# A change to a kernel

A Trainium2 kernel in Tile. Each change is traced through the code before it is run; then its result is given, and at the end why.

## The inputs

From the reference program:

~~~python
D_MODEL = 2048
BATCH = 1
SEQ = 256
DEPTH = 1
LRU_WIDTH = D_MODEL // 2
LRU_HEADS = 8
LRU_BLOCK = LRU_WIDTH // LRU_HEADS
LRU_CONV = 4
LRU_C = 8.0
N_HEADS = 8
N_KV_HEADS = 2
GQA = N_HEADS // N_KV_HEADS
HEAD_DIM = (D_MODEL - LRU_WIDTH) // N_HEADS
ATTN_WIDTH = N_HEADS * HEAD_DIM
KV_WIDTH = N_KV_HEADS * HEAD_DIM
MIX_WIDTH = LRU_WIDTH + ATTN_WIDTH
N_BRANCH = 3
CMP_BLOCK = 32
CMP_STRIDE = 16
SEL_BLOCK = 64
N_SEL = 16
N_LOCAL_SEL = 2
WINDOW = 512
Q_BLOCK = 128
IN_WIDTH = 2 * LRU_WIDTH + ATTN_WIDTH + 6 * KV_WIDTH + N_BRANCH * N_HEADS
D_FF = 3 * D_MODEL
FFN_CONV = 3
EPS = 1e-6
NEG_INF = -1e30
FORCE_SCORE = 1e4
kernel_name = 'hymba_rglru_nsa_convffn_block'
~~~

The reference program's inputs, by name, type and shape:

~~~text
x: float32 [1, 256, 2048]
g_mix: float32 [1, 2048]
w_in: float32 [1, 2048, 4632]
lru_conv_w: float32 [1, 4, 1024]
lru_conv_b: float32 [1, 1024]
lru_wa: float32 [1, 8, 128, 128]
lru_ba: float32 [1, 1024]
lru_wx: float32 [1, 8, 128, 128]
lru_bx: float32 [1, 1024]
lru_lambda: float32 [1, 1024]
cmp_pe_k: float32 [1, 32, 128]
cmp_w1_k: float32 [1, 4096, 128]
cmp_b1_k: float32 [1, 128]
cmp_w2_k: float32 [1, 128, 128]
cmp_pe_v: float32 [1, 32, 128]
cmp_w1_v: float32 [1, 4096, 128]
cmp_b1_v: float32 [1, 128]
cmp_w2_v: float32 [1, 128, 128]
g_lru_out: float32 [1, 1024]
g_attn_out: float32 [1, 1024]
w_out: float32 [1, 2048, 2048]
g_ffn: float32 [1, 2048]
w_up: float32 [1, 2048, 12288]
ffn_conv_w: float32 [1, 3, 6144]
ffn_conv_b: float32 [1, 6144]
w_down: float32 [1, 6144, 2048]
g_final: float32 [2048]
~~~

## The kernel

This version passes the check below. Parts that the changes do not touch are left out, as marked.

~~~python
from collections import deque
from contextlib import ExitStack
import concourse.bass as bass
import concourse.tile as tile
from concourse import mybir
from concourse._compat import with_exitstack
from concourse.masks import make_causal_mask, make_identity
F32 = mybir.dt.float32
F32R = mybir.dt.float32r
AF = mybir.ActivationFunctionType
OP = mybir.AluOpType
AX = mybir.AxisListType
P = 128
S = 256
NB = S // P
D = 2048
KT = D // P
LRU = 1024
HEADS = 8
KVH = 2
GQA = HEADS // KVH
FF = 3 * D
NC = 15
CB = 32
CS = 16
EPS = 1e-6
NEG = -1e30
QSCALE = 128 ** -0.5
LOAD = 2048
PART = 1024
LOOK_LOAD = 5
LOOK_SPLIT = 2
FF_CUT = 3
TILE_NS = 655
TAIL = 8
C_X, C_G, C_Q, C_KC, C_VC, C_KS, C_VS, C_KW, C_VW, C_BG = (
    0, 1024, 2048, 3072, 3328, 3584, 3840, 4096, 4352, 4608)
class Part:
    def __init__(self, load, k0, nk, cols, mm, post):
        self.load, self.k0, self.nk, self.cols = load, k0, nk, cols
        self.mm, self.post, self.pre = mm, post, None
        self.hi = self.lo = None
class Lane:
    def __init__(self):
        self.tasks, self.due = deque(), 0
    def add(self, task):
        self.tasks.append(task)
    def run(self, now):
        while self.tasks and self.due <= now:
            try:
                self.due = max(self.due, now - TILE_NS) + next(self.tasks[0])
            except StopIteration:
                self.tasks.popleft()
    def drain(self):
        for t in self.tasks:
            for _ in t:
                pass
        self.tasks.clear()
@with_exitstack
def hymba_block(ctx, tc, x, g_mix, w_in, lru_conv_w, lru_conv_b, lru_wa, lru_ba, lru_wx, lru_bx, lru_lambda,
# ... lines 61 to 63 left out
    PSUM = bass.MemoryType.PSUM
    pool = lambda name, bufs=1, **kw: ctx.enter_context(tc.tile_pool(name=name, bufs=bufs, **kw))
    cst = pool("cst")
    resp = pool("res")
    actx = pool("actx", KT // 4 * 2)
    acty = pool("acty", KT // 4 * 2)
    rawp = pool("raw", 3)
    hip = pool("hi", 4)
    lop = pool("lo", 4)
    sm = pool("sm", 2)
    ps_mm = pool("ps_mm", 2, space=PSUM)
    ps_s = pool("ps_s", 2, space=PSUM)
    ps_t = pool("ps_t", 2, space=PSUM)
    mm = nc.tensor.matmul
    tt = nc.vector.tensor_tensor
    stt = nc.vector.scalar_tensor_tensor
    ts = nc.vector.tensor_scalar
    act = nc.scalar.activation
    ident = cst.tile([P, P], F32, name="ident")
    make_identity(nc, ident)
    xr = resp.tile([P, NB, D], F32, name="xr")
    x3 = x[0].rearrange("(b p) c -> p b c", p=P)
    def load_x(cg):
        nc.sync.dma_start(xr[:, :, cg * 512:(cg + 1) * 512], x3[:, :, cg * 512:(cg + 1) * 512])
    gm_row = cst.tile([KT, P], F32, name="gm_row")
    load_x(0)
    nc.scalar.dma_start(gm_row, g_mix[0].rearrange("(k p) -> k p", p=P))
    warm = rawp.tile([P, LOAD], F32, name="raw")[:, :256]
    nc.vector.memset(warm, 0.0)
    wps = ps_s.tile([P, 512], F32, name="s")
    for _ in range(6):
        mm(wps[:, :256], lhsT=warm[:, :P], rhs=warm, start=True, stop=True)
    rows = cst.tile([98, P], F32, name="rows")
    frow = cst.tile([96, 2, P], F32, name="frow")
    perow = cst.tile([64, P], F32, name="perow")
    r128 = lambda v: v.rearrange("(k p) -> k p", p=P)
    def load_vectors():
        q = nc.gpsimd
        q.dma_start(perow[0:32], cmp_pe_k[0])
        q.dma_start(perow[32:64], cmp_pe_v[0])
        q.dma_start(rows[80:81], cmp_b1_k)
        q.dma_start(rows[81:82], cmp_b1_v)
        q.dma_start(rows[0:32], lru_conv_w[0].rearrange("t (k p) -> (t k) p", p=P))
        for r, v in ((32, lru_conv_b), (40, lru_ba), (48, lru_bx), (56, lru_lambda), (64, g_lru_out), (72, g_attn_out)):
            q.dma_start(rows[r:r + 8], r128(v[0]))
        q.dma_start(rows[82:98], r128(g_ffn[0]))
        q.dma_start(frow[:, 0], ffn_conv_w[0, 0:2].rearrange("t (k p) -> (t k) p", p=P))
        q.dma_start(frow[0:48, 1], r128(ffn_conv_w[0, 2]))
        q.dma_start(frow[48:96, 1], r128(ffn_conv_b[0]))
    load_vectors()
    ones = cst.tile([P, 1], F32, name="ones")
    nc.vector.memset(ones, 1.0)
    cmask = cst.tile([P, P], F32, name="cmask")
    make_causal_mask(nc, cmask, mask_val=NEG)
    cval = cst.tile([P, NB, NC], F32, name="cval")
    cneg = cst.tile([P, NB, NC], F32, name="cneg")
# ... lines 120 to 124 left out
    gm = cst.tile([P, KT], F32, name="gm")
    vec = cst.tile([P, 98], F32, name="vec")
    fvec = cst.tile([P, 2, 96], F32, name="fvec")
    pe = cst.tile([P, 64], F32, name="pe")
    cols = lambda dst, src, n: (lambda t: (nc.tensor.transpose(t[:, :n], src, ident[:n, :n]),
                                           nc.vector.tensor_copy(dst, t[:, :n])))(ps_t.tile([P, 512], F32, name="pt"))
# ... lines 131 to 133 left out
    g_lru = lambda t: vec[:, 64 + t:65 + t]
    g_att = lambda t: vec[:, 72 + t:73 + t]
# ... lines 136 to 138 left out
    def inv_sqrt(v, y):
        w = v.shape[-1]
        r = sm.tile([P, w], F32, name="rms_r")
        t = sm.tile([P, w], F32, name="rms_t")
# ... lines 143 to 150 left out
        tt(y, r, t, op=OP.mult)
    def inv_rms(total, n, name):
        v = sm.tile(total.shape, F32, name="rms_v")
        y = cst.tile(total.shape, F32, name=name)
        ts(v, total, 1.0 / n, EPS, op0=OP.mult, op1=OP.add)
        inv_sqrt(v, y)
        return y
    def across(rs, name):
        t = ps_t.tile([P, 512], F32, name="pt")
        for b in range(NB):
            mm(t[:, b * P:(b + 1) * P], lhsT=rs[:, b:b + 1].to_broadcast([P, P]), rhs=ident, start=True, stop=True)
        r = cst.tile([P, S], F32, name=name)
        nc.vector.tensor_copy(r, t[:, :S])
        return r
    def over_pair(r):
        return r.unsqueeze(1).to_broadcast([P, 2, S])
    def split_new(p, name):
        return p.tile([P, 4, S], F32R, name=name), p.tile([P, 4, S], F32R, name=name)
    def transpose_in(cg, g, dst):
        hi, lo = dst
        for pair in range(2):
            t = ps_t.tile([P, 512], F32, name="pt")
            for j in range(2):
                c = cg * 512 + (pair * 2 + j) * P
                for b in range(NB):
                    nc.tensor.transpose(t[:, j * S + b * P:j * S + (b + 1) * P], xr[:, b, c:c + P], ident)
            for j in range(2):
                i = pair * 2 + j
                gain = g(cg * 4 + i)
                src = t[:, j * S:(j + 1) * S]
                act(hi[:, i], src, AF.Copy, scale=gain)
                stt(lo[:, i], src, gain, hi[:, i].bitcast(F32), op0=OP.mult, op1=OP.subtract)
    junk = cst.tile([P, 512], mybir.dt.bfloat16, name="junk")
    def squares(dst, cg):
        for b in range(NB):
            act(junk, xr[:, b, cg * 512:(cg + 1) * 512], AF.Square, accum_out=dst[:, b, cg:cg + 1])
    parts = []
    lanes = {n: Lane() for n in ("x", "att", "lru", "gate")}
    def group(w, c0, ncols, kts, mm_fn, post, cuts=None, row0=0):
        part_k = PART // ncols
        load_k = LOAD // ncols // part_k * part_k
        cuts = cuts or [min(load_k, kts - k) for k in range(0, kts, load_k)]
        state, mine = {}, []
        for i, n in enumerate(cuts):
            k = sum(cuts[:i])
            src = w[row0 + k * P:row0 + (k + n) * P, c0:c0 + ncols].rearrange("(k p) c -> p k c", p=P)
            ld = {"src": src, "n": n, "cols": ncols, "k0": k, "tile": None, "room": None}
            for j in range(0, n, part_k):
                m = min(part_k, n - j)
                mine.append(Part(ld, k + j, m, ncols, (mm_fn, state, kts), post if k + j + m == kts else None))
        parts.extend(mine)
        return mine
    def emit_load(ld):
        size = ld["n"] * ld["cols"]
        room, at = ld["room"] or ({}, 0)
        t = room["t"] if at else rawp.tile([P, LOAD], F32, name="raw")
        room["t"] = t
        ld["tile"] = t[:, at:at + size].rearrange("p (k c) -> p k c", k=ld["n"])
        nc.sync.dma_start(ld["tile"], ld["src"])
    def emit_split(p):
        if p.pre:
            p.pre()
        i = p.k0 - p.load["k0"]
        src = p.load["tile"][:, i:i + p.nk].rearrange("p k c -> p (k c)")
        hi = hip.tile([P, PART], F32R, name="hi")
        lo = lop.tile([P, PART], F32R, name="lo")
        n = p.nk * p.cols
        act(hi[:, :n], src, AF.Copy)
        tt(lo[:, :n], src, hi[:, :n].bitcast(F32), op=OP.subtract)
        p.hi = hi[:, :n].rearrange("p (k c) -> p k c", k=p.nk)
        p.lo = lo[:, :n].rearrange("p (k c) -> p k c", k=p.nk)
    def run_stream():
        il = isp = 0
        now = 0
        for i, p in enumerate(parts):
# ... lines 226 to 235 left out
            for j in range(p.nk):
                fn(p, j, p.k0 + j, state, kts)
                now += TILE_NS * p.cols // 256
                if p.post and j == p.nk - 1:
                    p.post(state)
                for lane in lanes.values():
                    lane.run(now)
    on_load = {}
    def mm_weights_still(ah, al):
        def fn(p, j, k, st, kts):
            if k == 0:
                st["ps"] = ps_mm.tile([P, 2, 512], F32, name="mm")
            h, l = ah(k), al(k)
            for m in range(2):
                o = st["ps"][:, m, :S]
                wh, wl = p.hi[:, j, m * P:(m + 1) * P], p.lo[:, j, m * P:(m + 1) * P]
                mm(o, lhsT=wh, rhs=h, start=k == 0, stop=False)
                mm(o, lhsT=wh, rhs=l, start=False, stop=False)
                mm(o, lhsT=wl, rhs=h, start=False, stop=k == kts - 1)
        return fn
    def mm_weights_move(ah, al):
        def fn(p, j, k, st, kts):
            if k == 0:
                st["ps"] = ps_mm.tile([P, 2, 512], F32, name="mm")
            for b in range(NB):
                o = st["ps"][:, b, :p.cols]
                h, l = ah(k)[:, b * P:(b + 1) * P], al(k)[:, b * P:(b + 1) * P]
                mm(o, lhsT=h, rhs=p.hi[:, j], start=k == 0, stop=False)
                mm(o, lhsT=h, rhs=p.lo[:, j], start=False, stop=False)
                mm(o, lhsT=l, rhs=p.hi[:, j], start=False, stop=k == kts - 1)
        return fn
    xT = []
    xss = cst.tile([P, NB, 4], F32, name="xss")
    shared = {}
    def ready_x(cg):
        xT.append(split_new(actx, "ax"))
        transpose_in(cg, lambda k: gm[:, k:k + 1], xT[cg])
    def norm_x():
        for cg in range(4):
            squares(xss, cg)
            yield 2000
        cols(pe, perow, 64)
        cols(vec, rows, 98)
        tot = sm.tile([P, NB], F32, name="tot")
        nc.vector.tensor_reduce(tot, xss, axis=AX.X, op=OP.add)
        shared["rs"] = inv_rms(tot, D, "rs")
        yield 3000
        shared["rsb"] = across(shared["rs"], "rsb")
        rsq = cst.tile([P, S], F32, name="rsbq")
        nc.vector.tensor_scalar_mul(rsq, shared["rsb"], QSCALE)
        shared["rsbq"] = rsq
        rsh = cst.tile([P, NB], F32, name="rsh")
        nc.vector.tensor_scalar_mul(rsh, shared["rs"], 0.5)
        shared["rsh"] = rsh
        blocks(0)
        yield 1000
        blocks(1)
    xh = lambda k: xT[k // 4][0][:, k % 4]
    xl = lambda k: xT[k // 4][1][:, k % 4]
    still_x, move_x = mm_weights_still(xh, xl), mm_weights_move(xh, xl)
    mixctx = ExitStack()
    mix = mixctx.enter_context(tc.tile_pool(name="mix", bufs=1))
    kcat = mix.tile([P, KVH, 2, S], F32, name="kcat")
    vnat = [mix.tile([P, NB, 2, 256], F32R, name=f"vnat{i}") for i in range(2)]
    qT = mix.tile([P, HEADS, S], F32, name="qT")
    gates = mix.tile([P, NB, 24], F32, name="gates")
    kcmp = mix.tile([P, KVH * NC], F32, name="kcmp")
    vcmp = [mix.tile([NC, KVH, P], F32R, name=f"vcmp{i}") for i in range(2)]
    cmpctx = ExitStack()
    cmpp = cmpctx.enter_context(tc.tile_pool(name="cmpp", bufs=1))
    kvc = cmpp.tile([P, 2, KVH, S], F32, name="kvc")
    w2 = cmpp.tile([P, 2, P], F32, name="w2")
    kbs = [cmpp.tile([P, CB, 2, KVH * NC], F32R, name=f"kbs{i}") for i in range(2)]
    NST = 4 * KVH * NC
    def post_cmp_in(which):
        def post(st):
            nc.vector.tensor_copy(kvc[:, which], st["ps"][:, :, :S])
        return post
    def blocks(which):
        nc.gpsimd.tensor_tensor(kvc[:, which], kvc[:, which], over_pair(shared["rsb"]), op=OP.mult)
        src = kvc[:, which].rearrange("p v (n l) -> p l v n", l=CS)
        kb = cmpp.tile([P, CB, KVH * NC], F32, name="kb")
        dst = kb.rearrange("p l (v n) -> p l v n", v=KVH)
        for half in range(2):
            for v in range(KVH):
                off = pe[:, which * CB + half * CS:which * CB + (half + 1) * CS]
                nc.gpsimd.tensor_tensor(dst[:, half * CS:(half + 1) * CS, v], src[:, :, v, half:half + NC],
                                        off.unsqueeze(2).to_broadcast([P, CS, NC]), op=OP.add)
        act(kbs[which][:, :, 0], kb, AF.Copy)
        tt(kbs[which][:, :, 1], kb, kbs[which][:, :, 0].bitcast(F32), op=OP.subtract)
    def mm_cmp(which):
        def fn(p, j, k, st, kts):
            if k % 2:
                return
            if k == 0:
                st["ps"] = ps_s.tile([P, 512], F32, name="s")
            o = st["ps"][:NST, :2 * P]
            w = kbs[which][:, k:k + 2].rearrange("p l a n -> p (l a n)")
            for m, src in enumerate((p.hi, p.lo)):
                mm(o, lhsT=w, rhs=src[:, j:j + 2].rearrange("p k c -> p (k c)"), start=k == 0 and m == 0,
                   stop=k == kts - 2 and m == 1)
        return fn
    def post_cmp(which):
        n = KVH * NC
        def post(st):
            lanes["x"].add(finish_cmp(st["ps"]))
        def finish_cmp(ps):
            ho = cmpp.tile([NST, 2 * P], F32, name="ho")
            nc.vector.tensor_copy(ho, ps[:NST, :2 * P])
            yield 2000
            t = ps_t.tile([P, 512], F32, name="pt")
            nc.tensor.transpose(t[:, :NST], ho[:, P:], ident[:NST, :NST])
            nc.tensor.transpose(t[:, :NST // 2], ho[:NST // 2, :P], ident[:NST // 2, :NST // 2])
            h = cmpp.tile([P, n], F32, name="h")
            nc.vector.tensor_reduce(h, t[:, :NST].rearrange("p (a n) -> p n a", a=4), axis=AX.X, op=OP.add)
            hT = cmpp.tile([P, n], F32, name="hT")
            act(hT, h, AF.Gelu_apprx_tanh, bias=vec[:, 80 + which:81 + which])
            yield 4000
            t = ps_t.tile([P, 512], F32, name="pt")
# ... lines 355 to 357 left out
            else:
# ... lines 359 to 363 left out
                tt(vcmp[1], src, vcmp[0].bitcast(F32), op=OP.subtract)
                cmpctx.close()
                open_mixers()
        return post
    def post_keys(br):
        def post(st):
            tt(kcat[:, :, br], st["ps"][:, :, :S], over_pair(shared["rsb"]), op=OP.mult)
        return post
    def post_values(br):
        def post(st):
            for b in range(NB):
                src, rs = st["ps"][:, b, :256], shared["rs"][:, b:b + 1]
                act(vnat[0][:, b, br], src, AF.Copy, scale=rs)
                stt(vnat[1][:, b, br], src, rs, vnat[0][:, b, br].bitcast(F32), op0=OP.mult, op1=OP.subtract)
            if br == 1:
                for b in range(NB):
                    act(gates[:, b], st["ps"][:, b, 256:280], AF.Tanh, scale=shared["rsh"][:, b:b + 1])
                ts(gates, gates, 0.5, 0.5, op0=OP.mult, op1=OP.add)
        return post
    def post_q(i):
        def post(st):
            tt(qT[:, 2 * i:2 * i + 2], st["ps"][:, :, :S], over_pair(shared["rsbq"]), op=OP.mult)
            if i % 2 == 1:
                yA.append(split_new(acty, "ay"))
                for b in range(NB):
                    lanes["att"].add(attention(i // 2, b))
        return post
    yA, yL = [], []
    att_sq = cst.tile([P, S], F32, name="att_sq")
    late = {}
    def open_mixers():
        late["at"] = mixctx.enter_context(tc.tile_pool(name="at", bufs=1))
        late["lr"] = mixctx.enter_context(tc.tile_pool(name="lr", bufs=1))
        lam = vec[:, 56:64]
        t = [sm.tile([P, 8], F32, name=f"sp{i}") for i in range(4)]
        sp = cst.tile([P, 8], F32, name="sp")
# ... lines 400 to 403 left out
        tt(t[1], t[0], t[1], op=OP.mult)
        tt(t[2], t[1], t[1], op=OP.mult)
# ... lines 406 to 408 left out
        stt(t[3], t[3], 1.0, t[1], op0=OP.add, op1=OP.mult)
        ts(t[0], lam, -1.0, 0.0, op0=OP.mult, op1=OP.max)
        stt(sp, t[3], 2.0, t[0], op0=OP.mult, op1=OP.add)
        late["sp2"] = cst.tile([P, 8], F32, name="sp2")
        late["sp4n"] = cst.tile([P, 8], F32, name="sp4n")
        late["vh"] = cst.tile([P, 16], F32, name="vh")
        nc.vector.tensor_scalar_mul(late["sp2"], sp, 2.0)
        nc.vector.tensor_scalar_mul(late["sp4n"], sp, -4.0)
        nc.vector.tensor_scalar_mul(late["vh"], vec[:, 40:56], 0.5)
    def attention(g, b):
        at = late["at"]
        nk = b + 1
        qs = slice(b * P, (b + 1) * P)
        nm = sm.tile([P, GQA, 2], F32, name="nm")
        tot = sm.tile([P, GQA, 3], F32, name="at_tot")
        cf = sm.tile([P, GQA, 3], F32, name="cf")
        c = ps_s.tile([P, 512], F32, name="s")
# ... lines 426 to 428 left out
        pc = at.tile([P, GQA, NC], F32, name="pc")
        cm = sm.tile([P, GQA], F32, name="cm")
        tt(pc, c4, cneg[:, b].unsqueeze(1).to_broadcast([P, GQA, NC]), op=OP.add)
        nc.vector.tensor_reduce(cm, pc, axis=AX.X, op=OP.max)
        tt(pc, pc, cm.unsqueeze(2).to_broadcast([P, GQA, NC]), op=OP.subtract)
# ... lines 434 to 439 left out
        pr = at.tile([P, GQA, 2, S], F32, name="pr")
        for h0 in range(0, GQA, hpb):
            s = ps_s.tile([P, 512], F32, name="s")
# ... lines 443 to 461 left out
        o = ps_s.tile([P, 512], F32, name="s")
        steps = [(r, k) for r in range(2) for k in range(nk)] + [None]
        before = None
        def weigh(job, first, last):
            kp, p, v = job
            mm(o, lhsT=v[0], rhs=p[0][:kp], start=first, stop=False)
            mm(o, lhsT=v[0], rhs=p[1][:kp], start=False, stop=False)
            mm(o, lhsT=v[1], rhs=p[0][:kp], start=False, stop=last)
        for n, step in enumerate(steps):
            t = ps_t.tile([P, 512], F32, name="pt")
# ... lines 472 to 475 left out
            pT = [at.tile([P, 512], F32R, name=f"pT{n % 2}{i}") for i in range(2)]
            act(pT[0][:kp], t[:kp], AF.Copy)
            tt(pT[1][:kp], t[:kp], pT[0][:kp].bitcast(F32), op=OP.subtract)
            if before:
                weigh(before, n == 1, False)
            before = kp, pT, [v[:, step[1], step[0], g * P:(g + 1) * P] if step else c[:, g] for v, c in zip(vnat, vcmp)]
            yield 2000
        weigh(before, False, True)
        yield 900
        hi, lo = yA[g]
        sq = at.tile([P, 512], F32, name="sq")
        act(sq, o, AF.Square)
        for h in range(GQA):
            src = o[:, h * P:(h + 1) * P]
            gain = g_att(g * GQA + h)
            act(hi[:, h, qs], src, AF.Copy, scale=gain)
            stt(lo[:, h, qs], src, gain, hi[:, h, qs].bitcast(F32), op0=OP.mult, op1=OP.subtract)
        nc.gpsimd.tensor_tensor(sq[:, :256], sq[:, :256], sq[:, 256:], op=OP.add)
        nc.gpsimd.tensor_tensor(sq[:, :P], sq[:, :P], sq[:, P:256], op=OP.add)
        if g == 0:
            nc.gpsimd.tensor_copy(att_sq[:, qs], sq[:, :P])
        else:
            nc.gpsimd.tensor_tensor(att_sq[:, qs], att_sq[:, qs], sq[:, :P], op=OP.add)
        yield 1500
# ... lines 500 to 502 left out
    def channel_rms(sq, name):
        t = ps_t.tile([P, 512], F32, name="pt")
        for b in range(NB):
            mm(t[:, b:b + 1], lhsT=sq[:, b * P:(b + 1) * P], rhs=ones, start=True, stop=True)
        tot = sm.tile([P, NB], F32, name="tot")
        nc.vector.tensor_copy(tot, t[:, :NB])
        return inv_rms(tot, LRU, name)
    lru_sq = cst.tile([P, S], F32, name="lru_sq")
    hst = []
    def post_lru_x(i):
        def post(st):
            lr = late["lr"]
            xp = lr.tile([P, 2, S + 3], F32, name="xp")
            nc.gpsimd.memset(xp[:, :, 0:3], 0.0)
            tt(xp[:, :, 3:], st["ps"][:, :, :S], over_pair(shared["rsb"]), op=OP.mult)
            lanes["lru"].add(lru(i, xp))
        return post
    def lru(i, xp):
        lr = late["lr"]
        if i % 2 == 0:
            hst.append(acty.tile([P, 4, S], F32R, name="ay").bitcast(F32))
        u, r, it, e, s = (lr.tile([P, 2, S], F32, name=n) for n in ("u", "r", "it", "e", "s"))
        wg = lr.tile([P, 2, 2, P], F32, name="wg")
        nc.gpsimd.dma_start(wg[:, 0], lru_wa[0, 2 * i:2 * i + 2].rearrange("h p e -> p h e"))
        nc.gpsimd.dma_start(wg[:, 1], lru_wx[0, 2 * i:2 * i + 2].rearrange("h p e -> p h e"))
        for m in range(2):
            t = 2 * i + m
            nc.gpsimd.tensor_scalar(u[:, m], xp[:, m, 0:S], conv_w(0, t), conv_b(t), op0=OP.mult, op1=OP.add)
            for tap in range(1, 4):
                stt(u[:, m], xp[:, m, tap:tap + S], conv_w(tap, t), u[:, m], op0=OP.mult, op1=OP.add)
            yield 1500
        yield 700
        for m in range(2):
            t = 2 * i + m
            gp = ps_t.tile([P, 512], F32, name="pt")
            for j in range(2):
                mm(gp[:, j * S:(j + 1) * S], lhsT=wg[:, j, m], rhs=u[:, m], start=True, stop=True)
            act(r[:, m], gp[:, :S], AF.Tanh, scale=0.5, bias=late["vh"][:, t:t + 1])
            act(it[:, m], gp[:, S:], AF.Tanh, scale=0.5, bias=late["vh"][:, 8 + t:9 + t])
            act(e[:, m], r[:, m], AF.Exp, scale=late["sp4n"][:, t:t + 1], bias=late["sp4n"][:, t:t + 1])
            act(s[:, m], r[:, m], AF.Tanh, scale=late["sp2"][:, t:t + 1], bias=late["sp2"][:, t:t + 1])
            yield 1300
        f = lambda a: a.rearrange("p m s -> p (m s)")
        stt(f(e), f(e), 1.0, f(s), op0=OP.add, op1=OP.mult)
        nc.gpsimd.tensor_scalar(f(s), f(e), -1.0, 1.0, op0=OP.mult, op1=OP.add)
        stt(f(r), f(e), 2.0, f(e), op0=OP.subtract, op1=OP.mult)
        yield 1300
        stt(f(it), f(it), 1.0, f(u), op0=OP.add, op1=OP.mult)
        act(f(r), f(r), AF.Sqrt, scale=-0.25)
        tt(f(it), f(it), f(r), op=OP.mult)
        yield 1200
        for m in range(2):
            nc.vector.tensor_tensor_scan(hst[i // 2][:, (i % 2) * 2 + m], s[:, m], it[:, m], 0.0, op0=OP.mult, op1=OP.add)
        yield 700
    def post_lru_g(i):
        def post(st):
            gt = late["lr"].tile([P, 2, S], F32, name=f"gt{i % 2}")
            tt(gt, st["ps"][:, :, :S], over_pair(shared["rsb"]), op=OP.mult)
            lanes["gate"].add(lru_gate(i, gt))
        return post
    def lru_gate(i, gt):
        if i % 2 == 0:
            yL.append(split_new(acty, "ay") if i == 0 else split_new(actx, "ax"))
        hi, lo = yL[i // 2]
        f = lambda a: a.rearrange("p m s -> p (m s)")
        act(f(gt), f(gt), AF.Gelu_apprx_tanh)
        tt(gt, gt, hst[i // 2][:, (i % 2) * 2:(i % 2) * 2 + 2], op=OP.mult)
        yield 600
        for m in range(2):
            t, j = 2 * i + m, (i % 2) * 2 + m
            act(hi[:, j], gt[:, m], AF.Copy, scale=g_lru(t))
            stt(lo[:, j], gt[:, m], g_lru(t), hi[:, j].bitcast(F32), op0=OP.mult, op1=OP.subtract)
        yield 800
        for m in range(2):
            if i == 0 and m == 0:
                nc.gpsimd.tensor_tensor(lru_sq, gt[:, 0], gt[:, 0], op=OP.mult)
            else:
                nc.gpsimd.tensor_tensor(gt[:, m], gt[:, m], gt[:, m], op=OP.mult)
                nc.gpsimd.tensor_tensor(lru_sq, lru_sq, gt[:, m], op=OP.add)
        if i == 3:
            yield 8000
            shared["rsL"] = channel_rms(lru_sq, "rsL")
    hT = []
    hss = cst.tile([P, NB, 4], F32, name="hss")
    yh = lambda src: (lambda k: src[k // 4][0][:, k % 4])
    yl = lambda src: (lambda k: src[k // 4][1][:, k % 4])
    def post_out(kind, cg):
        def post(st):
            if cg == 0 and kind == 1:
                for lane in lanes.values():
                    lane.drain()
                mixctx.close()
            sl = slice(cg * 512, (cg + 1) * 512)
            for b in range(NB):
                stt(xr[:, b, sl], st["ps"][:, b], shared["rsL" if kind else "rsA"][:, b:b + 1], xr[:, b, sl], op0=OP.mult, op1=OP.add)
            if kind == 1:
                hT.append(split_new(actx, "ax"))
                transpose_in(cg, g_ff, hT[cg])
                squares(hss, cg)
                if cg == 3:
                    tot = sm.tile([P, NB], F32, name="tot")
                    nc.vector.tensor_reduce(tot, hss, axis=AX.X, op=OP.add)
                    shared["rsb2"] = across(inv_rms(tot, D, "rs2"), "rsb2")
                    cols(fvec[:, 0], frow[:, 0], 96)
                    cols(fvec[:, 1], frow[:, 1], 96)
                    late["ff"] = ctx.enter_context(tc.tile_pool(name="ff", bufs=2))
                    late["gf"] = pool("tail").tile([P, D], F32, name="gf")
                    nc.gpsimd.dma_start(late["gf"], bass.AP(tensor=g_final.tensor, offset=g_final.offset, ap=[[0, P], [1, D]]))
        return post
    FT = FF // P // FF_CUT
    aT = {}
    fss = cst.tile([P, NB, 4], F32, name="fss")
    def post_up_u(t0):
        def post(st):
            ff = late["ff"]
            up = ff.tile([P, 2, S + 2], F32, name="up")
            cv = ff.tile([P, 2, S], F32, name="cv")
            nc.gpsimd.memset(up[:, :, 0:2], 0.0)
            tt(up[:, :, 2:], st["ps"][:, :, :S], over_pair(shared["rsb2"]), op=OP.mult)
            for m in range(2):
                t = t0 + m
                ts(cv[:, m], up[:, m, 0:S], f_w(0, t), None, op0=OP.mult)
                stt(cv[:, m], up[:, m, 1:1 + S], f_w(1, t), cv[:, m], op0=OP.mult, op1=OP.add)
                stt(cv[:, m], up[:, m, 2:2 + S], f_w(2, t), cv[:, m], op0=OP.mult, op1=OP.add)
                act(cv[:, m], cv[:, m], AF.Gelu_apprx_tanh, bias=f_b(t))
            nc.gpsimd.tensor_tensor(cv, cv, over_pair(shared["rsb2"]), op=OP.mult)
            late["cv"] = cv
        return post
    def post_up_v(t0):
        def post(st):
            cv = late["cv"]
            i = t0 % FT
            if i % 4 == 0:
                aT[t0 // 4] = split_new(acty, "ay")
            hi, lo = (a[:, i % 4:i % 4 + 2] for a in aT[t0 // 4])
            tt(cv, st["ps"][:, :, :S], cv, op=OP.mult)
            act(hi, cv, AF.Copy)
            tt(lo, cv, hi.bitcast(F32), op=OP.subtract)
        return post
    def post_down(piece, cg):
        sl = slice(cg * 512, (cg + 1) * 512)
        def post(st):
            tt(xr[:, :, sl], st["ps"], xr[:, :, sl], op=OP.add)
            if piece == FF_CUT - 1:
                squares(fss, cg)
                for b in range(NB):
                    nc.gpsimd.tensor_tensor(xr[:, b, sl], xr[:, b, sl], late["gf"][:, sl], op=OP.mult)
                if cg == 2:
                    nc.vector.tensor_reduce(fpre, fss[:, :, :3], axis=AX.X, op=OP.add)
                    ts(fpre, fpre, 1.0 / D, EPS, op0=OP.mult, op1=OP.add)
                    act(junk[:, 0:1], ones, AF.Sqrt)
        return post
    fpre = cst.tile([P, NB], F32, name="fpre")
    def mm_tail(p, j, k, st, kts):
        if k == 0:
            st["ps"] = [ps_s.tile([P, 512], F32, name="s") for _ in range(NB)]
            st["rest"] = []
        rest = k >= kts - TAIL
        def one(b, p, j, k):
            o = st["ps"][b]
            h, l = dn(0)(k)[:, b * P:(b + 1) * P], dn(1)(k)[:, b * P:(b + 1) * P]
            tc.keep_in_program_order(mm(o, lhsT=h, rhs=p.hi[:, j], start=k == 0, stop=False))
            mm(o, lhsT=h, rhs=p.lo[:, j], start=False, stop=False)
            mm(o, lhsT=l, rhs=p.hi[:, j], start=False, stop=k == kts - 1)
        one(0, p, j, k)
        if rest:
            st["rest"].append((p, j, k))
        else:
            one(1, p, j, k)
        if k == kts - 1:
# ... lines 673 to 676 left out
    def finish(b, st):
        sl = slice(3 * 512, 4 * 512)
        h = xr[:, b, sl]
        v = sm.tile([P, 1], F32, name="fin_v")
        rs = sm.tile([P, 1], F32, name="fin_rs")
# ... lines 682 to 692 left out
    wi, wo, wu, wd = w_in[0], w_out[0], w_up[0], w_down[0]
    def by_turns(a, b):
        n = len(parts) - len(a) - len(b)
        parts[n:] = [p for pair in zip(a, b) for p in pair]
# ... lines 697 to 699 left out
    for cg in range(4):
        gk[cg + (cg > 0)].pre = lambda cg=cg: ready_x(cg)
    at = 0
    for p in parts:
        at = at if at % LOAD else 0
# ... lines 705 to 716 left out
    for i in range(4):
        group(wi, C_X + i * 256, 256, KT, still_x, post_lru_x(i))
    for i in range(4):
        group(wi, C_G + i * 256, 256, KT, still_x, post_lru_g(i))
    for kind, src, row0 in ((0, yA, LRU), (1, yL, 0)):
        for cg in range(4):
            group(wo, cg * 512, 512, LRU // P, mm_weights_move(yh(src), yl(src)), post_out(kind, cg), row0=row0)
    hh = lambda k: hT[k // 4][0][:, k % 4]
    hl = lambda k: hT[k // 4][1][:, k % 4]
    for piece in range(FF_CUT):
        for t0 in range(piece * FT, (piece + 1) * FT, 2):
            group(wu, t0 * P, 256, KT, mm_weights_still(hh, hl), post_up_u(t0))
            group(wu, FF + t0 * P, 256, KT, mm_weights_still(hh, hl), post_up_v(t0))
        base = piece * FT // 4
        dn = lambda which, base=base: lambda k: aT[base + k // 4][which][:, k % 4]
        for cg in range(4):
            end = piece == FF_CUT - 1 and cg == 3
            group(wd, cg * 512, 512, FT, mm_tail if end else mm_weights_move(dn(0), dn(1)),
                  None if end else post_down(piece, cg), row0=piece * FT * P)
    for cg in range(1, 4):
        on_load[2 * cg] = lambda cg=cg: load_x(cg)
    on_load[0] = lambda: lanes["x"].add(norm_x())
    lanes["x"].due = 6 * 4 * TILE_NS
    w2_load = lambda: [nc.gpsimd.dma_start(w2[:, i], w[0]) for i, w in enumerate((cmp_w2_k, cmp_w2_v))]
    on_load[9] = w2_load
    run_stream()
_INS = ['x', 'g_mix', 'w_in', 'lru_conv_w', 'lru_conv_b', 'lru_wa', 'lru_ba', 'lru_wx', 'lru_bx', 'lru_lambda',
        'cmp_pe_k', 'cmp_w1_k', 'cmp_b1_k', 'cmp_w2_k', 'cmp_pe_v', 'cmp_w1_v', 'cmp_b1_v', 'cmp_w2_v',
        'g_lru_out', 'g_attn_out', 'w_out', 'g_ffn', 'w_up', 'ffn_conv_w', 'ffn_conv_b', 'w_down', 'g_final']
_OUTS = [((1, S, D), 'float32')]
def kernel(**inputs):
# ... lines 748 to 752 left out
    for name in _INS:
        a = _np.ascontiguousarray(inputs[name])
        arrays[f"in_{name}_dram"] = a
        args.append(nc.dram_tensor(f"in_{name}_dram", a.shape, mybir.dt.from_np(a.dtype), kind="ExternalInput").ap())
    for i, (shape, dtype) in enumerate(_OUTS):
        args.append(nc.dram_tensor(f"out_{i}_dram", shape, mybir.dt.from_np(_np.dtype(dtype)), kind="ExternalOutput").ap())
# ... lines 759 to 763 left out
~~~

## The check

Each version is built for the chip and then run in the instruction-level simulator with its race detector on. The run must end, and the outputs must be finite and agree with the reference within bounds. A version can fail by a data race, a semaphore race, a deadlock, NaN or inf, wrong values, a read of memory that it has not written, or a refusal by the build. The simulator fills memory that was never written with NaN and refuses most reads of bytes that still belong to an earlier tile. Tile gives a tile its slot at its first write; tiles of one tag take their slots in the order in which the code first writes them, while other ready work may be reordered; a deadlock over slots is found when the kernel is built.

## Change 1, to the kernel above

~~~diff
--- before.py
+++ after.py
@@ -65,12 +65,12 @@
     pool = lambda name, bufs=1, **kw: ctx.enter_context(tc.tile_pool(name=name, bufs=bufs, **kw))
     cst = pool("cst")
     resp = pool("res")
-    actx = pool("actx", KT // 4 * 2)
-    acty = pool("acty", KT // 4 * 2)
+    acts = pool("acts", 2 * KT // 4)
     rawp = pool("raw", 3)
     hip = pool("hi", 4)
     lop = pool("lo", 4)
     sm = pool("sm", 2)
+    ev = pool("ev", 1)
     ps_mm = pool("ps_mm", 2, space=PSUM)
     ps_s = pool("ps_s", 2, space=PSUM)
     ps_t = pool("ps_t", 2, space=PSUM)
@@ -93,9 +93,12 @@
     wps = ps_s.tile([P, 512], F32, name="s")
     for _ in range(6):
         mm(wps[:, :256], lhsT=warm[:, :P], rhs=warm, start=True, stop=True)
-    rows = cst.tile([98, P], F32, name="rows")
-    frow = cst.tile([96, 2, P], F32, name="frow")
-    perow = cst.tile([64, P], F32, name="perow")
+    mixctx, cmpctx = ExitStack(), ExitStack()
+    mix = mixctx.enter_context(tc.tile_pool(name="mix", bufs=1))
+    cmpp = cmpctx.enter_context(tc.tile_pool(name="cmpp", bufs=1))
+    rows = cmpp.tile([98, P], F32, name="rows")
+    frow = cmpp.tile([96, 2, P], F32, name="frow")
+    perow = cmpp.tile([64, P], F32, name="perow")
     r128 = lambda v: v.rearrange("(k p) -> k p", p=P)
     def load_vectors():
         q = nc.gpsimd
@@ -164,10 +167,19 @@
         return r
     def over_pair(r):
         return r.unsqueeze(1).to_broadcast([P, 2, S])
-    def split_new(p, name):
-        return p.tile([P, 4, S], F32R, name=name), p.tile([P, 4, S], F32R, name=name)
+    def split_new():
+        return acts.tile([P, 4, 2, S], F32R, name="act")
+    def scratch_new():
+        return split_new().bitcast(F32)
+    def two_parts(dst, src, gain=None):
+        hi, lo = dst[:, 0], dst[:, 1]
+        if gain is None:
+            act(hi, src, AF.Copy)
+            tt(lo, src, hi.bitcast(F32), op=OP.subtract)
+        else:
+            act(hi, src, AF.Copy, scale=gain)
+            stt(lo, src, gain, hi.bitcast(F32), op0=OP.mult, op1=OP.subtract)
     def transpose_in(cg, g, dst):
-        hi, lo = dst
         for pair in range(2):
             t = ps_t.tile([P, 512], F32, name="pt")
             for j in range(2):
@@ -176,10 +188,7 @@
                     nc.tensor.transpose(t[:, j * S + b * P:j * S + (b + 1) * P], xr[:, b, c:c + P], ident)
             for j in range(2):
                 i = pair * 2 + j
-                gain = g(cg * 4 + i)
-                src = t[:, j * S:(j + 1) * S]
-                act(hi[:, i], src, AF.Copy, scale=gain)
-                stt(lo[:, i], src, gain, hi[:, i].bitcast(F32), op0=OP.mult, op1=OP.subtract)
+                two_parts(dst[:, i], t[:, j * S:(j + 1) * S], g(cg * 4 + i))
     junk = cst.tile([P, 512], mybir.dt.bfloat16, name="junk")
     def squares(dst, cg):
         for b in range(NB):
@@ -241,34 +250,46 @@
                 for lane in lanes.values():
                     lane.run(now)
     on_load = {}
-    def mm_weights_still(ah, al):
+    def mm_weights_still(src):
         def fn(p, j, k, st, kts):
             if k == 0:
                 st["ps"] = ps_mm.tile([P, 2, 512], F32, name="mm")
-            h, l = ah(k), al(k)
+            a = src(k)
+            last = k == kts - 1
             for m in range(2):
-                o = st["ps"][:, m, :S]
+                o = st["ps"][:, m]
                 wh, wl = p.hi[:, j, m * P:(m + 1) * P], p.lo[:, j, m * P:(m + 1) * P]
-                mm(o, lhsT=wh, rhs=h, start=k == 0, stop=False)
-                mm(o, lhsT=wh, rhs=l, start=False, stop=False)
-                mm(o, lhsT=wl, rhs=h, start=False, stop=k == kts - 1)
+                both = lambda: mm(o, lhsT=wh, rhs=a.rearrange("p a s -> p (a s)"), start=k == 0, stop=last)
+                if not last:
+                    both()
+                mm(o[:, S:], lhsT=wl, rhs=a[:, 0], start=False, stop=False)
+                if last:
+                    both()
         return fn
-    def mm_weights_move(ah, al):
+    def halves(dst, ps):
+        t = ev.tile([P, 2, S], F32, name="ev")
+        nc.scalar.copy(t, ps[:, :, S:])
+        tt(dst, ps[:, :, :S], t, op=OP.add)
+    def normed(a, rs):
+        nc.gpsimd.tensor_tensor(a, a, over_pair(shared[rs]), op=OP.mult)
+    def mm_weights_move(src):
         def fn(p, j, k, st, kts):
             if k == 0:
                 st["ps"] = ps_mm.tile([P, 2, 512], F32, name="mm")
             for b in range(NB):
-                o = st["ps"][:, b, :p.cols]
-                h, l = ah(k)[:, b * P:(b + 1) * P], al(k)[:, b * P:(b + 1) * P]
-                mm(o, lhsT=h, rhs=p.hi[:, j], start=k == 0, stop=False)
-                mm(o, lhsT=h, rhs=p.lo[:, j], start=False, stop=False)
-                mm(o, lhsT=l, rhs=p.hi[:, j], start=False, stop=k == kts - 1)
+                moving(st["ps"][:, b, :p.cols], src(k), b, p, j, k, kts)
         return fn
+    def moving(o, a, b, p, j, k, kts):
+        h, l = a[:, 0, b * P:(b + 1) * P], a[:, 1, b * P:(b + 1) * P]
+        first = mm(o, lhsT=h, rhs=p.hi[:, j], start=k == 0, stop=False)
+        mm(o, lhsT=h, rhs=p.lo[:, j], start=False, stop=False)
+        mm(o, lhsT=l, rhs=p.hi[:, j], start=False, stop=k == kts - 1)
+        return first
     xT = []
     xss = cst.tile([P, NB, 4], F32, name="xss")
     shared = {}
     def ready_x(cg):
-        xT.append(split_new(actx, "ax"))
+        xT.append(split_new())
         transpose_in(cg, lambda k: gm[:, k:k + 1], xT[cg])
     def norm_x():
         for cg in range(4):
@@ -276,6 +297,8 @@
             yield 2000
         cols(pe, perow, 64)
         cols(vec, rows, 98)
+        cols(fvec[:, 0], frow[:, 0], 96)
+        cols(fvec[:, 1], frow[:, 1], 96)
         tot = sm.tile([P, NB], F32, name="tot")
         nc.vector.tensor_reduce(tot, xss, axis=AX.X, op=OP.add)
         shared["rs"] = inv_rms(tot, D, "rs")
@@ -290,26 +313,21 @@
         blocks(0)
         yield 1000
         blocks(1)
-    xh = lambda k: xT[k // 4][0][:, k % 4]
-    xl = lambda k: xT[k // 4][1][:, k % 4]
-    still_x, move_x = mm_weights_still(xh, xl), mm_weights_move(xh, xl)
-    mixctx = ExitStack()
-    mix = mixctx.enter_context(tc.tile_pool(name="mix", bufs=1))
+    tiles_of = lambda src: (lambda k: src[k // 4][:, k % 4])
+    still_x, move_x = mm_weights_still(tiles_of(xT)), mm_weights_move(tiles_of(xT))
     kcat = mix.tile([P, KVH, 2, S], F32, name="kcat")
     vnat = [mix.tile([P, NB, 2, 256], F32R, name=f"vnat{i}") for i in range(2)]
     qT = mix.tile([P, HEADS, S], F32, name="qT")
     gates = mix.tile([P, NB, 24], F32, name="gates")
     kcmp = mix.tile([P, KVH * NC], F32, name="kcmp")
     vcmp = [mix.tile([NC, KVH, P], F32R, name=f"vcmp{i}") for i in range(2)]
-    cmpctx = ExitStack()
-    cmpp = cmpctx.enter_context(tc.tile_pool(name="cmpp", bufs=1))
     kvc = cmpp.tile([P, 2, KVH, S], F32, name="kvc")
     w2 = cmpp.tile([P, 2, P], F32, name="w2")
     kbs = [cmpp.tile([P, CB, 2, KVH * NC], F32R, name=f"kbs{i}") for i in range(2)]
     NST = 4 * KVH * NC
     def post_cmp_in(which):
         def post(st):
-            nc.vector.tensor_copy(kvc[:, which], st["ps"][:, :, :S])
+            halves(kvc[:, which], st["ps"])
         return post
     def blocks(which):
         nc.gpsimd.tensor_tensor(kvc[:, which], kvc[:, which], over_pair(shared["rsb"]), op=OP.mult)
@@ -367,7 +385,8 @@
         return post
     def post_keys(br):
         def post(st):
-            tt(kcat[:, :, br], st["ps"][:, :, :S], over_pair(shared["rsb"]), op=OP.mult)
+            halves(kcat[:, :, br], st["ps"])
+            normed(kcat[:, :, br], "rsb")
         return post
     def post_values(br):
         def post(st):
@@ -382,9 +401,11 @@
         return post
     def post_q(i):
         def post(st):
-            tt(qT[:, 2 * i:2 * i + 2], st["ps"][:, :, :S], over_pair(shared["rsbq"]), op=OP.mult)
+            q = qT[:, 2 * i:2 * i + 2]
+            halves(q, st["ps"])
+            normed(q, "rsbq")
             if i % 2 == 1:
-                yA.append(split_new(acty, "ay"))
+                yA.append(split_new())
                 for b in range(NB):
                     lanes["att"].add(attention(i // 2, b))
         return post
@@ -482,14 +503,10 @@
             yield 2000
         weigh(before, False, True)
         yield 900
-        hi, lo = yA[g]
-        sq = at.tile([P, 512], F32, name="sq")
+        sq = at.tile([P, 512], F32R, name="pT00").bitcast(F32)
         act(sq, o, AF.Square)
         for h in range(GQA):
-            src = o[:, h * P:(h + 1) * P]
-            gain = g_att(g * GQA + h)
-            act(hi[:, h, qs], src, AF.Copy, scale=gain)
-            stt(lo[:, h, qs], src, gain, hi[:, h, qs].bitcast(F32), op0=OP.mult, op1=OP.subtract)
+            two_parts(yA[g][:, h, :, qs], o[:, h * P:(h + 1) * P], g_att(g * GQA + h))
         nc.gpsimd.tensor_tensor(sq[:, :256], sq[:, :256], sq[:, 256:], op=OP.add)
         nc.gpsimd.tensor_tensor(sq[:, :P], sq[:, :P], sq[:, P:256], op=OP.add)
         if g == 0:
@@ -508,20 +525,23 @@
         nc.vector.tensor_copy(tot, t[:, :NB])
         return inv_rms(tot, LRU, name)
     lru_sq = cst.tile([P, S], F32, name="lru_sq")
-    hst = []
+    halfway = []
+    gated = []
     def post_lru_x(i):
         def post(st):
-            lr = late["lr"]
-            xp = lr.tile([P, 2, S + 3], F32, name="xp")
+            xp = late["lr"].tile([P, 2, S + 3], F32, name="xp")
             nc.gpsimd.memset(xp[:, :, 0:3], 0.0)
-            tt(xp[:, :, 3:], st["ps"][:, :, :S], over_pair(shared["rsb"]), op=OP.mult)
+            halves(xp[:, :, 3:], st["ps"])
+            normed(xp[:, :, 3:], "rsb")
             lanes["lru"].add(lru(i, xp))
         return post
     def lru(i, xp):
         lr = late["lr"]
         if i % 2 == 0:
-            hst.append(acty.tile([P, 4, S], F32R, name="ay").bitcast(F32))
-        u, r, it, e, s = (lr.tile([P, 2, S], F32, name=n) for n in ("u", "r", "it", "e", "s"))
+            halfway.append(scratch_new())
+        mine = halfway[i // 2][:, (i % 2) * 2:(i % 2) * 2 + 2]
+        q, iu = mine[:, :, 0], mine[:, :, 1]
+        u, r, e = (lr.tile([P, 2, S], F32, name=n) for n in ("u", "r", "e"))
         wg = lr.tile([P, 2, 2, P], F32, name="wg")
         nc.gpsimd.dma_start(wg[:, 0], lru_wa[0, 2 * i:2 * i + 2].rearrange("h p e -> p h e"))
         nc.gpsimd.dma_start(wg[:, 1], lru_wx[0, 2 * i:2 * i + 2].rearrange("h p e -> p h e"))
@@ -538,54 +558,59 @@
             for j in range(2):
                 mm(gp[:, j * S:(j + 1) * S], lhsT=wg[:, j, m], rhs=u[:, m], start=True, stop=True)
             act(r[:, m], gp[:, :S], AF.Tanh, scale=0.5, bias=late["vh"][:, t:t + 1])
-            act(it[:, m], gp[:, S:], AF.Tanh, scale=0.5, bias=late["vh"][:, 8 + t:9 + t])
+            act(iu[:, m], gp[:, S:], AF.Tanh, scale=0.5, bias=late["vh"][:, 8 + t:9 + t])
             act(e[:, m], r[:, m], AF.Exp, scale=late["sp4n"][:, t:t + 1], bias=late["sp4n"][:, t:t + 1])
-            act(s[:, m], r[:, m], AF.Tanh, scale=late["sp2"][:, t:t + 1], bias=late["sp2"][:, t:t + 1])
+            act(r[:, m], r[:, m], AF.Tanh, scale=late["sp2"][:, t:t + 1], bias=late["sp2"][:, t:t + 1])
             yield 1300
-        f = lambda a: a.rearrange("p m s -> p (m s)")
-        stt(f(e), f(e), 1.0, f(s), op0=OP.add, op1=OP.mult)
-        nc.gpsimd.tensor_scalar(f(s), f(e), -1.0, 1.0, op0=OP.mult, op1=OP.add)
-        stt(f(r), f(e), 2.0, f(e), op0=OP.subtract, op1=OP.mult)
+        stt(q, e, 1.0, r, op0=OP.add, op1=OP.mult)
+        stt(iu, iu, 1.0, u, op0=OP.add, op1=OP.mult)
         yield 1300
-        stt(f(it), f(it), 1.0, f(u), op0=OP.add, op1=OP.mult)
-        act(f(r), f(r), AF.Sqrt, scale=-0.25)
-        tt(f(it), f(it), f(r), op=OP.mult)
-        yield 1200
-        for m in range(2):
-            nc.vector.tensor_tensor_scan(hst[i // 2][:, (i % 2) * 2 + m], s[:, m], it[:, m], 0.0, op0=OP.mult, op1=OP.add)
-        yield 700
     def post_lru_g(i):
         def post(st):
-            gt = late["lr"].tile([P, 2, S], F32, name=f"gt{i % 2}")
-            tt(gt, st["ps"][:, :, :S], over_pair(shared["rsb"]), op=OP.mult)
-            lanes["gate"].add(lru_gate(i, gt))
-        return post
-    def lru_gate(i, gt):
-        if i % 2 == 0:
-            yL.append(split_new(acty, "ay") if i == 0 else split_new(actx, "ax"))
-        hi, lo = yL[i // 2]
-        f = lambda a: a.rearrange("p m s -> p (m s)")
-        act(f(gt), f(gt), AF.Gelu_apprx_tanh)
-        tt(gt, gt, hst[i // 2][:, (i % 2) * 2:(i % 2) * 2 + 2], op=OP.mult)
-        yield 600
-        for m in range(2):
-            t, j = 2 * i + m, (i % 2) * 2 + m
-            act(hi[:, j], gt[:, m], AF.Copy, scale=g_lru(t))
-            stt(lo[:, j], gt[:, m], g_lru(t), hi[:, j].bitcast(F32), op0=OP.mult, op1=OP.subtract)
-        yield 800
-        for m in range(2):
-            if i == 0 and m == 0:
-                nc.gpsimd.tensor_tensor(lru_sq, gt[:, 0], gt[:, 0], op=OP.mult)
-            else:
-                nc.gpsimd.tensor_tensor(gt[:, m], gt[:, m], gt[:, m], op=OP.mult)
-                nc.gpsimd.tensor_tensor(lru_sq, lru_sq, gt[:, m], op=OP.add)
-        if i == 3:
-            yield 8000
-            shared["rsL"] = channel_rms(lru_sq, "rsL")
+            gt = late["lr"].tile([P, 2, S], F32, name=f"gt{i}")
+            halves(gt, st["ps"])
+            normed(gt, "rsb")
+            gated.append(gt)
+            if i == 3:
+                lanes["lru"].add(recurrence())
+        return post
+    def recurrence():
+        room = scratch_new()
+        ms = [room[:, :, h] for h in range(2)]
+        for m, w in zip(ms, halfway):
+            stt(m, w[:, :, 0], 2.0, w[:, :, 0], op0=OP.subtract, op1=OP.mult)
+            nc.gpsimd.tensor_scalar(w[:, :, 0], w[:, :, 0], -1.0, 1.0, op0=OP.mult, op1=OP.add)
+        yield 2600
+        for m in ms:
+            act(m, m, AF.Sqrt, scale=-0.25)
+        yield 1500
+        for m, w in zip(ms, halfway):
+            tt(w[:, :, 1], w[:, :, 1], m, op=OP.mult)
+            yield 1500
+            for j in range(4):
+                nc.vector.tensor_tensor_scan(m[:, j], w[:, j, 0], w[:, j, 1], 0.0, op0=OP.mult, op1=OP.add)
+            yield 2000
+        for gt in gated:
+            act(gt, gt, AF.Gelu_apprx_tanh)
+        yield 2000
+        for i, gt in enumerate(gated):
+            tt(gt, gt, ms[i // 2][:, (i % 2) * 2:(i % 2) * 2 + 2], op=OP.mult)
+            if i % 2 == 0:
+                yL.append(split_new())
+            for m in range(2):
+                two_parts(yL[i // 2][:, (i % 2) * 2 + m], gt[:, m], g_lru(2 * i + m))
+            yield 1500
+            for m in range(2):
+                if i == 0 and m == 0:
+                    nc.gpsimd.tensor_tensor(lru_sq, gt[:, 0], gt[:, 0], op=OP.mult)
+                else:
+                    nc.gpsimd.tensor_tensor(gt[:, m], gt[:, m], gt[:, m], op=OP.mult)
+                    nc.gpsimd.tensor_tensor(lru_sq, lru_sq, gt[:, m], op=OP.add)
+            yield 1000
+        yield 5000
+        shared["rsL"] = channel_rms(lru_sq, "rsL")
     hT = []
     hss = cst.tile([P, NB, 4], F32, name="hss")
-    yh = lambda src: (lambda k: src[k // 4][0][:, k % 4])
-    yl = lambda src: (lambda k: src[k // 4][1][:, k % 4])
     def post_out(kind, cg):
         def post(st):
             if cg == 0 and kind == 1:
@@ -596,21 +621,19 @@
             for b in range(NB):
                 stt(xr[:, b, sl], st["ps"][:, b], shared["rsL" if kind else "rsA"][:, b:b + 1], xr[:, b, sl], op0=OP.mult, op1=OP.add)
             if kind == 1:
-                hT.append(split_new(actx, "ax"))
+                hT.append(split_new())
                 transpose_in(cg, g_ff, hT[cg])
                 squares(hss, cg)
                 if cg == 3:
                     tot = sm.tile([P, NB], F32, name="tot")
                     nc.vector.tensor_reduce(tot, hss, axis=AX.X, op=OP.add)
                     shared["rsb2"] = across(inv_rms(tot, D, "rs2"), "rsb2")
-                    cols(fvec[:, 0], frow[:, 0], 96)
-                    cols(fvec[:, 1], frow[:, 1], 96)
                     late["ff"] = ctx.enter_context(tc.tile_pool(name="ff", bufs=2))
                     late["gf"] = pool("tail").tile([P, D], F32, name="gf")
                     nc.gpsimd.dma_start(late["gf"], bass.AP(tensor=g_final.tensor, offset=g_final.offset, ap=[[0, P], [1, D]]))
         return post
     FT = FF // P // FF_CUT
-    aT = {}
+    aT = []
     fss = cst.tile([P, NB, 4], F32, name="fss")
     def post_up_u(t0):
         def post(st):
@@ -618,14 +641,15 @@
             up = ff.tile([P, 2, S + 2], F32, name="up")
             cv = ff.tile([P, 2, S], F32, name="cv")
             nc.gpsimd.memset(up[:, :, 0:2], 0.0)
-            tt(up[:, :, 2:], st["ps"][:, :, :S], over_pair(shared["rsb2"]), op=OP.mult)
+            halves(up[:, :, 2:], st["ps"])
+            normed(up[:, :, 2:], "rsb2")
             for m in range(2):
                 t = t0 + m
                 ts(cv[:, m], up[:, m, 0:S], f_w(0, t), None, op0=OP.mult)
                 stt(cv[:, m], up[:, m, 1:1 + S], f_w(1, t), cv[:, m], op0=OP.mult, op1=OP.add)
                 stt(cv[:, m], up[:, m, 2:2 + S], f_w(2, t), cv[:, m], op0=OP.mult, op1=OP.add)
                 act(cv[:, m], cv[:, m], AF.Gelu_apprx_tanh, bias=f_b(t))
-            nc.gpsimd.tensor_tensor(cv, cv, over_pair(shared["rsb2"]), op=OP.mult)
+            normed(cv, "rsb2")
             late["cv"] = cv
         return post
     def post_up_v(t0):
@@ -633,11 +657,11 @@
             cv = late["cv"]
             i = t0 % FT
             if i % 4 == 0:
-                aT[t0 // 4] = split_new(acty, "ay")
-            hi, lo = (a[:, i % 4:i % 4 + 2] for a in aT[t0 // 4])
-            tt(cv, st["ps"][:, :, :S], cv, op=OP.mult)
-            act(hi, cv, AF.Copy)
-            tt(lo, cv, hi.bitcast(F32), op=OP.subtract)
+                aT.append(split_new())
+            v = late["ff"].tile([P, 2, S], F32, name="v")
+            halves(v, st["ps"])
+            tt(v, v, cv, op=OP.mult)
+            two_parts(aT[t0 // 4][:, i % 4:i % 4 + 2].rearrange("p k a s -> p a k s"), v)
         return post
     def post_down(piece, cg):
         sl = slice(cg * 512, (cg + 1) * 512)
@@ -659,11 +683,7 @@
             st["rest"] = []
         rest = k >= kts - TAIL
         def one(b, p, j, k):
-            o = st["ps"][b]
-            h, l = dn(0)(k)[:, b * P:(b + 1) * P], dn(1)(k)[:, b * P:(b + 1) * P]
-            tc.keep_in_program_order(mm(o, lhsT=h, rhs=p.hi[:, j], start=k == 0, stop=False))
-            mm(o, lhsT=h, rhs=p.lo[:, j], start=False, stop=False)
-            mm(o, lhsT=l, rhs=p.hi[:, j], start=False, stop=k == kts - 1)
+            tc.keep_in_program_order(moving(st["ps"][b], last_act(k), b, p, j, k, kts))
         one(0, p, j, k)
         if rest:
             st["rest"].append((p, j, k))
@@ -720,18 +740,16 @@
         group(wi, C_G + i * 256, 256, KT, still_x, post_lru_g(i))
     for kind, src, row0 in ((0, yA, LRU), (1, yL, 0)):
         for cg in range(4):
-            group(wo, cg * 512, 512, LRU // P, mm_weights_move(yh(src), yl(src)), post_out(kind, cg), row0=row0)
-    hh = lambda k: hT[k // 4][0][:, k % 4]
-    hl = lambda k: hT[k // 4][1][:, k % 4]
+            group(wo, cg * 512, 512, LRU // P, mm_weights_move(tiles_of(src)), post_out(kind, cg), row0=row0)
+    still_h = mm_weights_still(tiles_of(hT))
     for piece in range(FF_CUT):
         for t0 in range(piece * FT, (piece + 1) * FT, 2):
-            group(wu, t0 * P, 256, KT, mm_weights_still(hh, hl), post_up_u(t0))
-            group(wu, FF + t0 * P, 256, KT, mm_weights_still(hh, hl), post_up_v(t0))
-        base = piece * FT // 4
-        dn = lambda which, base=base: lambda k: aT[base + k // 4][which][:, k % 4]
+            group(wu, t0 * P, 256, KT, still_h, post_up_u(t0))
+            group(wu, FF + t0 * P, 256, KT, still_h, post_up_v(t0))
+        last_act = lambda k, base=piece * FT // 4: aT[base + k // 4][:, k % 4]
         for cg in range(4):
             end = piece == FF_CUT - 1 and cg == 3
-            group(wd, cg * 512, 512, FT, mm_tail if end else mm_weights_move(dn(0), dn(1)),
+            group(wd, cg * 512, 512, FT, mm_tail if end else mm_weights_move(last_act),
                   None if end else post_down(piece, cg), row0=piece * FT * P)
     for cg in range(1, 4):
         on_load[2 * cg] = lambda cg=cg: load_x(cg)
~~~

### Trace

1. Hunks in order.
- Pools: `actx` and `acty` (8 slots each) become `acts` with `2 * KT // 4` = 8 slots; new pool `ev`, 1 slot.
- `mix` and `cmpp` open earlier; `rows`, `frow`, `perow` move into `cmpp`.
- `split_new` returns one `[P, 4, 2, S]` tile of tag `act`; `scratch_new` and `two_parts` are new.
- `transpose_in` calls `two_parts`.
- `mm_weights_still` uses a 512-column rhs and both halves of each PSUM bank; `halves`, `normed`, `moving` are new.
- The `fvec` transposes move into `norm_x`.
- `post_cmp_in`, `post_keys`, `post_q` use `halves`; `yA` comes from `acts`.
- Attention: `sq` takes tag `pT00`.
- LRU: `halfway`, `room`, `yL` come from `acts`; the scan and gating move to `recurrence`; `gt0` to `gt3`.
- `hT` and `aT` come from `acts`; new tile `v` in `ff`.
- `mm_tail` and the group calls are rewired.

2. PSUM flags in `mm_weights_still`. `o = st["ps"][:, m]` is 512 fp32, one bank per m. At k=0, `both()` has `start=True` and writes all 512 columns. Then `mm(o[:, S:], lhsT=wl, rhs=a[:, 0], start=False)` adds onto columns 256 to 511, whose bits are set. At k=7 both matmuls accumulate. At k=15 the `wl` matmul comes first and `both()` closes the group with `stop=True`. The Trainium skill, "PSUM — Partial Sum Buffer", states that a first matmul clears bits over its own bank only, so m=1 leaves m=0 intact. The low half holds wh·h and the high half holds wh·l + wl·h, the three old terms. `a` is `[P, 2, S]`, contiguous, so the rearrange is legal.

3. `halves`. `nc.scalar.copy(t, ps[:, :, S:])` and `tt(dst, ps[:, :, :S], t)` put ScalarE and VectorE on the same banks. Can they overlap? The add reads `t`, so it depends on the copy. It has one PSUM input, which is the limit for VectorE. `normed` runs on GpSimd with SBUF operands only. Each `ev` tile is freed by its add, so one slot serialises without a cycle.

4. Moved vectors. `frow` is written by `load_vectors` and now read in `norm_x`, ahead of `blocks(0)`. `cmpctx.close()` sits in `finish_cmp`, downstream of `kbs`, which `blocks` writes. `mix` opens before `cmpp` and closes after it. The reads of `rows` and `frow` therefore come before the close.

5. `sq` on tag `pT00`, one slot. For b=0 there are 3 steps and for b=1 there are 5, so the last n is even and the last `pT[0]` has tag `pT00`. Its last readers are in `weigh(before, False, True)`, which also finishes `o`. `act(sq, o, AF.Square)` needs both events, and neither depends on `sq`. That slot wait can be met.

6. The count of `act` slots. One tile is 4·2·256·4 = 8192 bytes per partition, the size of an old hi/lo pair. The old pools held 16 tiles of 4 KiB, or 8 pairs, so 8 slots is the same 64 KiB. The tiles:
- slots 1 to 4: `xT[0..3]`, each read by every `still_x` group up to the last `C_G` group (i=3).
- `yA[0]`, `yA[1]`: written in `attention`, read by the `wo` kind 0 groups.
- `halfway[0]`, `halfway[1]`: first written in `lru(0)` and `lru(2)`, read in `recurrence`.

That makes 8 live tiles, which exactly fills the pool. The old `hst` tiles were 4 KiB each and are now 8 KiB each. All 8 fit without any release, in whichever order the lanes emit them.

7. `recurrence`. It is added in `post_lru_g(3)`, after the last matmul that reads `xT`. `room` is tile 9. Its first write, `stt(m, w[:, :, 0], 2.0, ...)`, needs a slot, and the four `xT` slots come free once group `C_G` i=3 ends; `xT[0]` frees after its k=3. `yL[0]` and `yL[1]` are tiles 10 and 11 and take two more. Do those matmuls need anything later? They need weight splits and a `ps_mm` slot, freed by `halves(gt, ...)` into separate tags `gt0` to `gt3`. None of these depends on `room`. The `lru` lane is a queue, so all four `lru(i)` tasks are emitted before `recurrence`, and `halfway` has both entries.

8. Emission order for `yL`. The first kind 1 group calls `tiles_of(yL)` at k=0, before the `lane.drain()` in its post. `recurrence` must have appended `yL[0]` by then and `yL[1]` by k=4, and written them. The yields before the last `two_parts` sum to 2600 + 1500 + 2·3500 + 2000 + 3·2500 = 20600. The kind 0 groups give 4·8 steps of 655·512/256 = 1310, or 41920. Each yield can round up to one step, about 13 yields and at most 17000 more. The total of 37600 is inside 41920. The `lru` tasks cost 7600 each against 16·655 = 10480 per group, so the lane is empty by then. `rsL` is covered by the drain.

9. `hT` and `aT`. In the post of kind 1, cg=0, the live tiles are `yL[0..1]`; `yA`, `halfway` and `room` have had their last reads. `hT[0..3]` bring the count to at most 6. After kind 1, `hT` holds 4 slots up to the last `wu` group. FT = 48/3 = 16, so each piece makes 4 `aT` tiles, appended at t0 = 0, 4, 8, 12 and indexed `t0 // 4`. The sum is 8. `aT[4]` at t0=16 waits for an `aT[0..3]` slot, and the down groups of piece 0, emitted earlier, free these. `last_act` in `mm_tail` resolves to base 8, the last piece.

10. LRU values. The old `e` after `(e+1)·s` is now `q = (e+1)·r`, with `r` overwritten in place after the Exp has read it. `m = (q−2)·q` is read before GpSimd rewrites q to 1−q, an ordering that Tile tracks. Then come the Sqrt with scale −0.25, `iu·m`, and the scan into `m[:, j]` with channel j = (i%2)·2+m. The formulas are the old ones. `two_parts` on `aT` sees `[P, a, k, s]`, so `dst[:, 0]` is `[P, 2, S]`, matching `v`.

11. SBUF. `cst` loses 2 KiB to `cmpp` and `ev` adds 2 KiB. `lr` drops `it` and `s` and adds `gt2` and `gt3`, net zero. `at` loses `sq`, 2 KiB. `ff` gains 4 KiB, after `mixctx` has closed. During the compression phase the total grows by 2 KiB. The full total cannot be formed, since parts of `attention` and `run_stream` are left out.

12. Operand typing. `halfway`, `room` and `sq` are float32r tiles used through `bitcast(F32)`, and only ScalarE, VectorE and GpSimd touch them. None feeds a matmul. Whether the builder objects to this view, the Trainium skill does not say.

13. Weighing. No printed line gives a certain fault. The riskiest point is the exactly full `acts` pool at the first write of `room`, closed by `if i == 3: lanes["lru"].add(recurrence())`, which places it after the last reader of `xT`. Residual risks, in order: a build refusal for the extra 2 KiB or for the new access patterns, a slot deadlock through reordering, and the timing margin of step 8. The forecast is a pass.

Verdict before the run: it passes the check (chance of passing: 66 in 100).

### Result

The version deadlocked.

~~~text
DeadlockException: Deadlock detected!
Tile hi_9727 (needed by I-9729, InstActivation from kernel.py::227) is waiting for a slot of tag 'hi' (without tag= or offset=, a tile's tag is its name) of pool 'hi' (bufs=4); all of that tag's slots are held by hi_9661, hi_9679, hi_9683, hi_9707.
If the tiles on a line above must be live at the same time, raise bufs= for their tag or give some of them another tag.
  line 777, in kernel: with tile.TileContext(nc, schedule_with_timeline_sim=True) as tc:
~~~

## Trying a fix

The message says that four `hi` tiles are held and a fifth split waits, so matmuls reading them never issue. From `hi_9683` to `hi_9707` are 24 numbers: a split's 4, a down part's 12 matmuls, and 8 for `post_down` at piece 2, `cg == 2`. So the held tiles are likely the first parts of `mm_tail`; lines of `run_stream` are left out. There change 1 altered one order: `tc.keep_in_program_order(moving(...))` marks the first matmul after all three are recorded, where the old line marked it at once. A mark tied to the latest recorded instructions likely orders that first matmul behind its own successors, a cycle. One repair is to mark before the second matmul is recorded; `moving` can do so and stay shared.

~~~diff
--- before.py
+++ after.py
@@ -280,10 +280,9 @@
                 moving(st["ps"][:, b, :p.cols], src(k), b, p, j, k, kts)
         return fn
-    def moving(o, a, b, p, j, k, kts):
+    def moving(o, a, b, p, j, k, kts, mark=lambda ins: ins):
         h, l = a[:, 0, b * P:(b + 1) * P], a[:, 1, b * P:(b + 1) * P]
-        first = mm(o, lhsT=h, rhs=p.hi[:, j], start=k == 0, stop=False)
+        mark(mm(o, lhsT=h, rhs=p.hi[:, j], start=k == 0, stop=False))
         mm(o, lhsT=h, rhs=p.lo[:, j], start=False, stop=False)
         mm(o, lhsT=l, rhs=p.hi[:, j], start=False, stop=k == kts - 1)
-        return first
     xT = []
     xss = cst.tile([P, NB, 4], F32, name="xss")
@@ -684,5 +683,5 @@
         rest = k >= kts - TAIL
         def one(b, p, j, k):
-            tc.keep_in_program_order(moving(st["ps"][b], last_act(k), b, p, j, k, kts))
+            moving(st["ps"][b], last_act(k), b, p, j, k, kts, tc.keep_in_program_order)
         one(0, p, j, k)
         if rest:
~~~

The tail again records a matmul, marks it, and only then records the other two, as in the version that passed, so no mark can point backwards. `mm_weights_move` passes no mark and is unchanged. No tile, slot or byte is added. The risk is that the place was read wrongly from the numbers, since the ordering call and parts of `run_stream` are not printed, or that the simulator finds a second fault. A pass is likely. Chance of passing: 83 in 100.

The patched version passed the check.

The pass confirms that the place of the mark decided it: this patch alone turns the deadlock into a pass, so it cures the fault for the check (not run on a chip). It gives up none of the change and adds no order beyond the kernel's before the change. What the call records, and that the held tiles belong to `mm_tail`, stay inferred; the try guessed at left-out lines of `run_stream` there.

## Why change 1 failed

The two runs show that the build deadlocks when `tc.keep_in_program_order` is called only after two later matmuls of the same group are traced, and passes when it is called directly after the matmul it marks; how late the call may come at most is not shown. Before the change its argument was the matmul itself, so the call fell between the first and the second of the three. An argument that is a helper's return value is evaluated in full first, so `return first` handed over the same instruction too late. Whether the late call closes a cycle through the accumulating successors was not isolated.

On a chip. The build stops while the instructions are being ordered, so no program exists and nothing reaches a chip.

The trace in hindsight. No step visited the `keep_in_program_order` line. Step 1 dismissed it as "`mm_tail` and the group calls are rewired", and step 9 checked only that `last_act` in `mm_tail` resolves to base 8. Extracting `moving` was taken as neutral, although the diff shows the call's argument growing from one matmul to three. The 4 slots of tag `hi`, which neither the change nor the patch touches, are only where the stop shows: 4 parts whose matmuls do not issue fill them.

Step 13, "No printed line gives a certain fault", rested on that gap, ranked `acts` as the riskiest point and wrongly forecast a pass. Its residual "slot deadlock through reordering" named neither pool nor line. The counts of steps 6, 9 and 11 recount correctly; in step 8, 13·1310 is 17030 where it writes 17000, which leaves its margin. The patched version passes with that code unchanged.

To carry over. When instructions are moved into a helper and a scheduling call such as `tc.keep_in_program_order` wraps the helper's return value, check which instructions are now traced before that call.
